# A change to a kernel

A Trainium2 kernel in Tile. Each change is traced through the code before it is run; then its result is given, and at the end why.

## The inputs

From the reference program:

~~~python
D_MODEL = 1024
BATCH = 1
SEQ = 256
DEPTH = 2
CHUNK = 64
EPS = 1e-6
ROPE_BASE = 10000.0
RET_HEADS = 4
RET_DIM = 128
RET_VDIM = 128
ATT_HEADS = 8
ATT_DIM = 64
ATT_LEFT_CHUNKS = 8
REL_CLIP = 128
REL_SIZE = CHUNK - 1 + REL_CLIP + 1
SB_HEADS = 16
SB_DIM = 64
SB_BLOCK = 128
N_EXPERTS = 16
N_GROUPS = 4
TOP_K = 2
D_EXPERT = 512
N_EVEN = (DEPTH + 1) // 2
N_ODD = DEPTH // 2
RET_W = RET_HEADS * RET_DIM
RET_VW = RET_HEADS * RET_VDIM
ATT_W = ATT_HEADS * ATT_DIM
EVEN_IN = 2 * RET_W + 2 * RET_VW + 3 * ATT_W
EVEN_MIX = RET_VW + ATT_W
EVEN_SPLITS = (RET_W, 2 * RET_W, 2 * RET_W + RET_VW, 2 * RET_W + 2 * RET_VW,
               2 * RET_W + 2 * RET_VW + ATT_W, 2 * RET_W + 2 * RET_VW + 2 * ATT_W)
SB_W = SB_HEADS * SB_DIM
ODD_IN = 3 * SB_W
HEAD_DIM = 64
ROPE_DIM = HEAD_DIM // 4
ROPE_THETA = 500000.0
Q_BLOCK = 128
FOX_HEADS = D_MODEL // (2 * HEAD_DIM)
NSA_HEADS = D_MODEL // (2 * HEAD_DIM)
NSA_KV_GROUPS = 2
NSA_HPG = NSA_HEADS // NSA_KV_GROUPS
def setup_inputs(seed=0):
    out = dict(first_inputs(seed))
    for name, value in second_inputs(seed + 1).items():
        if name != "x":
            out[name + "_2"] = value
    return out
def setup_inputs(seed=0):
    import zlib
    import numpy as np
    out = dict(_drawn_inputs(seed))
    spreads = {}
    factors = {'att_q_norm_g': 8.0,
     'att_k_norm_g': 3.837,
     'ev_cmp_pos_k_2': 29.431,
     'ev_cmp_pos_v_2': 4.089,
     'od_lambda_2': 8.0,
     'od_subln_g_2': 64.0,
     'att_rel_bias': 3.241}
    for name, (base, spread) in spreads.items():
        noise = np.random.default_rng([zlib.crc32(name.encode()), seed]).standard_normal(out[name].shape)
        drawn = base * np.exp(spread * noise) if base else spread * noise
        out[name] = __import__('jax').numpy.asarray(drawn.astype(out[name].dtype))
    for name, factor in factors.items():
        out[name] = (out[name] * factor).astype(out[name].dtype)
    return out
~~~

## The kernel

This version passes the check below. Parts that the changes do not touch are left out, as marked.

~~~python
import math
from collections import deque
from contextlib import ExitStack, contextmanager
import numpy as np
import concourse.bass as bass
import concourse.tile as tile
from concourse import mybir
from concourse._compat import with_exitstack
F32 = mybir.dt.float32
F32R = mybir.dt.float32r
BF16 = mybir.dt.bfloat16
I32 = mybir.dt.int32
# ... lines 13 to 17 left out
P = 128
# ... lines 19 to 52 left out
def shape_constants():
# ... lines 54 to 59 left out
    keep, ko = _pack([
# ... lines 61 to 67 left out
        ("before", np.tile(np.concatenate([np.arange(4)[None, :] > np.arange(4)[:, None],
                                           np.arange(4)[None, :] < np.arange(4)[:, None]], axis=1).reshape(1, 32), (P, 1))),
# ... lines 70 to 72 left out
        ("slots", np.tile(np.arange(1, 257), (P, 1))),
# ... lines 74 to 101 left out
    return {"keep": keep, "masks": masks, "first": first, "hot": np.ascontiguousarray(hot)}, ko, fo
class Net:
    def __init__(self, ctx, tc, I, C, ko, fo):
        self.tc, self.nc, self.I, self.C = tc, tc.nc, I, C
# ... lines 106 to 111 left out
        self.sp = en(tc.tile_pool(name="sp", bufs=2))
# ... lines 113 to 118 left out
        self.stream, self.split_units, self.raws, self.live, self.hold = deque(), deque(), {}, 0, False
# ... lines 120 to 135 left out
    def bank(self, shape, name="bk", dt=F32):
# ... lines 137 to 141 left out
        elif len(shape) == 4:
# ... lines 143 to 185 left out
    def plan_out(self, W, order=None):
# ... lines 187 to 208 left out
        I = self.I
# ... lines 210 to 395 left out
    def norm_cols(self, ps, hT, t, k0, A=None, B=None, act=None):
# ... lines 397 to 402 left out
        f = self.sp.tile([P, 4, P], F32, tag="e1", name="hTf")
# ... lines 404 to 447 left out
    def start(self):
        nc, I = self.nc, self.I
        self.kt = self.gp.tile([P, self.C["keep"].shape[1]], F32, name="kt")
# ... lines 451 to 462 left out
        cc = self.sp.tile([8, P], F32, tag="gt", name="cc")
        o, r, n = self.ko["inv2"]
        self.dma(cc, I["c"].rearrange("o (k p) -> (o k) p", p=P))
        self.dma(self.kt[:, 0:o + n], self.C["keep"][:, 0:o + n])
# ... lines 467 to 469 left out
    def biases(self):
        I = self.I
        v = self.sp.tile([P, P], F32, tag="e2", name="v1")
# ... lines 473 to 480 left out
    def vectors(self):
        nc, I = self.nc, self.I
        o = sum(self.ko["inv2"][::2])
        v2 = self.sp.tile([P, P], F32, tag="e2", name="v2")
        mk = self.sp.tile([P, 3 * P], F32, tag="e2", name="mk")
        small = lambda out, in_: self.tc.keep_in_program_order(nc.gpsimd.dma_start(out, in_))
        nc.vector.memset(v2, 0.0)
        self.dma(self.kt[:, o:], self.C["keep"][:, o:])
# ... lines 489 to 516 left out
    def ada(self, n):
        nc, I = self.nc, self.I
        for l, w, half in [self.ada_todo.popleft() for _ in range(n)]:
# ... lines 520 to 531 left out
            row = self.sp.tile([P, 512], F32, tag="gt", name="adarow")
# ... lines 533 to 555 left out
    def out_start(self, oT, W, ks, parts, order=None):
# ... lines 557 to 593 left out
    def add_gated(self, gate):
        V = self.nc.vector
        def done(t, ps):
            for c in range(2):
                tmp = self.sp.tile([P, 512], F32, tag="e2", name="gt2")
# ... lines 599 to 602 left out
    def post_norm(self, ps, t, gbc):
# ... lines 604 to 609 left out
        for c in range(2):
            tmp.append(self.sp.tile([P, 512], F32, tag="e2", name="gt2"))
# ... lines 612 to 626 left out
    def att_rows(self, ap, qT, kT, more=None, mask=None, scale=1.0, tag=""):
# ... lines 628 to 632 left out
        if more is not None:
            more(ps)
# ... lines 635 to 646 left out
    def p_T(self, ap, p, bufs=2):
# ... lines 648 to 659 left out
    def weights_rows(self, ap, qT, kT, more=None, mask=None, gate=None):
        V = self.nc.vector
        p, sm = self.att_rows(ap, qT, kT, more, mask)
# ... lines 663 to 676 left out
    def rel_setup(self):
        nc, I = self.nc, self.I
        hot = self.sp.tile([96, 2, 384], F32, tag="xn", name="hot", bufs=1)
        self.dma(hot, self.C["hot"].rearrange("(a p) u -> p a u", p=96))
        rb = self.sp.tile([8, 192], F32, tag="e2", name="rb")
# ... lines 682 to 686 left out
        rbT = self.sp.tile([96, 2, 8], F32, tag="gt", name="rbT")
# ... lines 688 to 691 left out
        ext = self.sp.tile([8, 384], F32, tag="gt", name="rbE")
# ... lines 693 to 695 left out
    def mixer0(self):
        nc, I = self.nc, self.I
        W = I["even_w_in"][0]
        fo = self.fo
        with self.phase("m0") as ap:
# ... lines 701 to 736 left out
            def rotated(dst):
                def evac(t, ps):
                    v = ps.rearrange("p (h two d) -> p h two d", h=4, two=2)
                    t1 = self.sp.tile([P, 4, 2, 64], F32, tag="e1", name="e1")
                    t2 = self.sp.tile([P, 4, 2, 64], F32, tag="e2", name="e2")
# ... lines 742 to 755 left out
            def normed(i, g, scale):
                def evac(t, ps):
                    sq = self.sp.tile([P, 512], F32, tag="e1", name="e1")
# ... lines 759 to 764 left out
                    qn = self.sp.tile([P, 8, 64], F32, tag="e2", name="e2")
# ... lines 766 to 801 left out
            for t in range(2):
                sq = self.sp.tile([P, 512], F32, tag="e1", name="e1")
# ... lines 804 to 807 left out
                g = self.sp.tile([P, 4, 128], F32, tag="e2", name="e2")
# ... lines 809 to 824 left out
            def scores(h):
# ... lines 826 to 828 left out
                def more(ps):
                    for i in range(2):
                        mm(ps[:, 0:128], anti, hk[:, i, 128:256], start=False, stop=False)
                        mm(ps[:, 128:384], anti, hk[:, i, :], start=False, stop=False)
                at[h] = self.weights_rows(ap, att["qk"][b:b + 64, 0, h // 2, :], att["qk"][b:b + 64, 1, h // 2, :], more, "chunk")
# ... lines 834 to 848 left out
    def moe(self, l):
        nc, I, tc = self.nc, self.I, self.tc
# ... lines 851 to 853 left out
        with self.phase(f"moe{l}", MOE_RING, True) as mp:
# ... lines 855 to 859 left out
            rwa = self.sp.tile([P, KD, NE], F32, tag="gt", name="rwa")
            rwh = mp.tile([P, KD, NE], F32R, name="rwh")
            rwl = mp.tile([P, KD, NE], F32R, name="rwl")
# ... lines 863 to 867 left out
            rb = mp.tile([NE, 1], F32, name="rb")
# ... lines 869 to 871 left out
            sc = mp.tile([P, 2, 16], F32, name="sc")
            xh = mp.tile([P, 2, D], F32R, name="xh")
            xl = mp.tile([P, 2, D], F32R, name="xl")
# ... lines 875 to 886 left out
            def scored(t):
                lg = self.sp.tile([NE, P], F32, tag="gt", name="lg")
                nc.scalar.activation(lg, pl[t], AF.Identity, bias=rb)
                self.tr(pt[:, t, :], lg)
                nc.scalar.activation(sc[:, t, :], pt[:, t, :], AF.Sigmoid)
            self.run(self.norm_tile(self.x, 0, xn, 0, hT, 0))
            logits(0)
            self.norm_rows(self.x, 1, xn, 1)
            for k0 in (0, 4):
                self.norm_cols(self.norm_turn(xn, 1, k0), hT, 1, k0)
            logits(1)
            scored(0)
            parts(0)
            parts(1)
            scored(1)
            sel = mp.tile([P, 2, 16], F32, name="sel")
            V.tensor_tensor(sel, sc, rbias.unsqueeze(1).to_broadcast([P, 2, 16]), op=ALU.add)
            def rank(val, n, nm):
                c = self.sp.tile([P, n, 4, 8], F32, tag="gt", name=nm + "c")
                own = val.unsqueeze(3).to_broadcast([P, n, 4, 4])
                other = val.unsqueeze(2).to_broadcast([P, n, 4, 4])
                V.tensor_tensor(c[:, :, :, 0:4], other, own, op=ALU.is_gt)
                V.tensor_tensor(c[:, :, :, 4:8], other, own, op=ALU.is_ge)
                m = self.k("before").rearrange("p (a b) -> p a b", a=4).unsqueeze(1).to_broadcast([P, n, 4, 8])
                V.tensor_tensor(c, c, m, op=ALU.mult)
                r = mp.tile([P, n, 4], F32, name=nm + "r")
                V.tensor_reduce(r, c, axis=AX.X, op=ALU.add)
                return r
            sel4 = sel.rearrange("p t (g e) -> p (t g) e", e=4)
            pair = mp.tile([P, 8, 6], F32, name="pair")
            V.tensor_tensor(pair[:, :, 0:3], sel4[:, :, 0:3], sel4[:, :, 1:4], op=ALU.add)
            V.tensor_tensor(pair[:, :, 3:5], sel4[:, :, 0:2], sel4[:, :, 2:4], op=ALU.add)
            V.tensor_tensor(pair[:, :, 5:6], sel4[:, :, 0:1], sel4[:, :, 3:4], op=ALU.add)
            gs = mp.tile([P, 2, 4], F32, name="gs")
            V.tensor_reduce(gs.rearrange("p t g -> p (t g)"), pair, axis=AX.X, op=ALU.max)
            re = rank(sel4, 8, "e")
            rg = rank(gs, 2, "g")
            V.tensor_scalar(re, re, 1.5, None, op0=ALU.is_lt)
            pick = mp.tile([P, 2, 16], BF16, name="pick")
            V.scalar_tensor_tensor(pick.rearrange("p t (g e) -> p (t g) e", e=4),
                                   rg.rearrange("p t g -> p (t g)").unsqueeze(2).to_broadcast([P, 8, 4]), 0.5, re,
                                   op0=ALU.is_lt, op1=ALU.mult)
            pr = self.bank([P, 2, 16], name="pr")
            ones = self.b16["ones"]
            mm(pr[:, 0, :], self.b16["lexc"], pick[:, 0, :], start=True, stop=True)
            mm(pr[:, 1, :], ones, pick[:, 0, :], start=True, stop=False)
            mm(pr[:, 1, :], self.b16["lexc"], pick[:, 1, :], start=False, stop=True)
            rk = mp.tile([P, 2, 16], F32, name="rk")
            V.scalar_tensor_tensor(rk, pr, 1.0, pick, op0=ALU.add, op1=ALU.mult)
            pc = self.bank([1, 16], name="pc")
            mm(pc, ones[:, 0:1], pick[:, 0, :], start=True, stop=False)
            mm(pc, ones[:, 0:1], pick[:, 1, :], start=False, stop=True)
            cnt = mp.tile([1, 8], F32, name="cnt")
            V.tensor_reduce(cnt, pc.rearrange("p (a b) -> p a b", b=2), axis=AX.X, op=ALU.max)
            V.tensor_tensor(cnt[:, 7:8], cnt[:, 0:1], cnt[:, 7:8], op=ALU.max)
            cnti = mp.tile([1, 8], I32, name="cnti")
            V.tensor_copy(cnti, cnt)
            cs = mp.tile([P, 2, 16], F32, name="cs")
            V.tensor_tensor(cs, sc, pick, op=ALU.mult)
            den = mp.tile([P, 2], F32, name="den")
            V.tensor_reduce(den, cs, axis=AX.X, op=ALU.add)
            V.reciprocal(den, den)
            V.tensor_tensor(cs, cs, den.unsqueeze(2).to_broadcast([P, 2, 16]), op=ALU.mult)
            ch = mp.tile([P, 2, 16], F32R, name="ch")
            cl = mp.tile([P, 2, 16], F32R, name="cl")
            self.split(cs, ch, cl)
            def hot(ps, c0, n):
                m = 2 * len(ps)
                oh = mp.tile([P, 2, m, n], F32R, tag=f"oh{m}", name="oh")
                io = slots[:, c0:c0 + n].unsqueeze(1).to_broadcast([P, m, n])
                for t in range(2):
                    e = rk[:, t, 2 * ps[0]:2 * ps[0] + m].unsqueeze(2).to_broadcast([P, m, n])
                    V.tensor_tensor(oh[:, t, :, :], e, io, op=ALU.is_equal)
                return oh.rearrange("p t e s -> p t (e s)")
            def gather(oh, hg):
                n = oh.shape[2]
                per = min(512 // n, 4)
                for b0 in range(0, KD, per):
                    ph = self.bank([P, per, n], name="ph")
                    for b in range(per):
                        for i, (t, xx) in enumerate(((0, xh), (0, xl), (1, xh), (1, xl))):
                            mm(ph[:, b, :], xx[:, t, 128 * (b0 + b):128 * (b0 + b) + 128], oh[:, t, :],
                               start=i == 0, stop=i == 3)
                    for b in range(per):
# ... lines 971 to 985 stand in the diff
                    e = 2 * p + i % 2
                    nc.scalar.copy(ws[m * i:m * i + m, :], pw[m * i:m * i + m, e:e + 1])
                return Sm, ws
            def up(p, W):
                if p % 2 == 0:
                    oh = hot((p, p + 1), 0, 64)
                    hg = self.sp.tile([P, KD, 256], F32, tag="xn", name="hg", bufs=1)
                    gather(oh, hg)
                    self.first = oh, hg
                oh, hg = self.first
                q = slice(128 * (p % 2), 128 * (p % 2) + 128)
                pg = self.bank([P, 512], name="pg")
                pu = self.bank([P, 512], name="pu")
                for w, pp in ((W[0], pg), (W[1], pu)):
                    for k in range(KD):
                        for j in range(2):
                            mm(pp[64 * j:64 * j + 64, :], hg[:, k, q][:, 64 * j:64 * j + 64], w[j][k // 4][:, k % 4, :],
                               start=k == 0, stop=k == KD - 1, tile_position=(0, 64 * j))
                Sm, ws = places([oh[:, t, q] for t in range(2)], p, 0)
                hd = self.sp.tile([P, 512], F32, tag="e1", name="hd")
                nc.scalar.activation(hd, pg, AF.Silu)
                V.tensor_tensor(hd, hd, pu, op=ALU.mult)
                pt = self.bank([P, 4, P], name="hT")
                for k in range(4):
                    self.tr(pt[:, k, :], hd[:, 128 * k:128 * k + 128])
                hidT = self.sp.tile([P, 4, P], F32, tag="e2", name="hidT")
                V.tensor_copy(hidT, pt)
                return hidT, Sm, ws
            def scatter(py, t, c, Sm, eh, el):
                mm(py, Sm, eh, start=True, stop=False)
                mm(py, Sm, el, start=False, stop=True)
                xs = self.x[:, t, 512 * c:512 * c + 512]
                V.tensor_tensor(xs, xs, py, op=ALU.add)
            def down(W, hidT, Sm, ws, last=False):
                eo = self.htp.tile([P, 4, 512], F32R, tag="hThi", name="eo")
                for c in range(2):
                    cs = slice(512 * c, 512 * c + 512)
                    po = self.bank([P, 512], name="po")
                    for k in range(4):
                        for j in range(2):
                            mm(po[64 * j:64 * j + 64, :], hidT[:, k, 64 * j:64 * j + 64],
                               W[2][j][k // 2][:, k % 2, cs], start=k == 0, stop=k == 3, tile_position=(0, 64 * j))
                    of = self.sp.tile([P, 512], F32, tag="gt", name="of")
                    V.scalar_tensor_tensor(of, po, ws, gate[:, cs], op0=ALU.mult, op1=ALU.mult)
                    self.split(of, eo[:, c, :], eo[:, 2 + c, :])
                    if last and c == 0:
                        self.table("natural_log_exp_and_others")
                if last:
                    self.split_ahead(PRE)
                for c in range(2):
# ... lines 1036 to 1042 stand in the diff
                pp = self.bank([P, 512], name="pgu")
                for gu in ((0, 1),) if W else ((0,), (1,)):
                    w = W[:2] if W else [weights(src, 512, p) if c in gu else None
                                         for c, src in enumerate(("exp_w_gate", "exp_w_up"))]
                    for k in range(KD):
                        for c in gu:
                            for j in range(2):
                                i = 2 * c + j
                                mm(pp[32 * i:32 * i + 32, :], hg[:, k, 32 * j:32 * j + 32], w[c][j][k // 4][:, k % 4, :],
# ... lines 1052 to 1066 stand in the diff
                    for i in range(4):
                        j, c = i % 2, i // 2
                        mm(po[32 * i:32 * i + 32, :], hidT[:, k, 32 * j:32 * j + 32],
                           w[j][k // 2][:, k % 2, 512 * c:512 * c + 512], start=k == 0, stop=k == 3,
                           tile_position=(0, 32 * i))
                of = self.sp.tile([P, 512], F32, tag="gt", name="of")
                for c in range(2):
                    h = slice(64 * c, 64 * c + 64)
                    V.scalar_tensor_tensor(of[h, :], po[h, :], ws[h, :], gate[h, 512 * c:512 * c + 512], op0=ALU.mult,
                                           op1=ALU.mult)
                eo = self.htp.tile([P, 4, 512], F32R, tag="hThi", name="eo")
                self.split(of, eo[:, 0, :], eo[:, 1, :])
                for c in range(2):
# ... lines 1080 to 1109 stand in the diff
        V, Sc = nc.vector, nc.scalar
        mm = nc.tensor.matmul
        with self.phase("m1") as ap:
            oT = ap.tile([P, KD, S], F32R, name="oTh"), ap.tile([P, KD, S], F32R, name="oTl")
            hT = self.norm_T(self.x, *self.scale_shift(1, 0))
            part = {}
            nuinc = ap.tile([P, P], F32R, name="nuinc")
            nones = ap.tile([P, P], F32R, name="nones")
            V.tensor_copy(nuinc, self.k("nuinc"))
            V.tensor_copy(nones, self.k("nones"))
            def dense(g):
                qT = ap.tile([P, 2, S], F32, tag="qT", name="qT", bufs=2)
                kT = ap.tile([P, 2, S], F32, tag="kT", name="kT", bufs=2)
                v = ap.tile([P, 2, 256], F32, tag="v", name="v", bufs=2)
                part[g] = qT, kT, v
                yield from self.lin_rows(hT, W[:, 2048 + 256 * g:2304 + 256 * g], lambda t, ps: self.copy(v[:, t, :], ps))
                yield from self.lin_cols(hT, W[:, 256 * g:256 * g + 256],
                                         lambda b, ps: Sc.activation(qT[:, b, :], ps, AF.Copy, scale=0.125))
                yield from self.lin_cols(hT, W[:, 1024 + 256 * g:1280 + 256 * g], lambda b, ps: self.copy(kT[:, b, :], ps))
            st = {}
            def scores(i):
                if i % 4 == 0:
                    self.drain()
                    if i < 12:
                        self.todo.append(dense(i // 4 + 1))
                    else:
                        self.todo.append(self.out_start(oT, I["odd_w_out"][0], 6, [(0, 0), (0, 1), (1, 0)]))
                b, m = 64 * (i % 2), i % 4 // 2
                qT, kT, _ = part[i // 4]
                q, k = qT[b:b + 64, m, :], kT[b:b + 64, m, :]
                z = self.bank([P, 384], name="z")
                mm(z[:, 0:256], k[:, 0:128], q, start=True, stop=False)
                mm(z[:, 256:384], k[:, 128:256], q[:, 128:256], start=False, stop=False)
                self.add_mask(z, "stick")
                u = ap.tile([P, 384], F32, tag="u", name="u", bufs=4)
                V.tensor_scalar(u, z, 60.0, None, op0=ALU.min)
                Sc.activation(u, u, AF.Exp)
                Sc.activation(u, u, AF.Ln, bias=1.0)
                V.tensor_tensor(u, u, z, op=ALU.max)
                uh = ap.tile([P, 384], F32R, tag="uh", name="uh", bufs=3)
                ul = ap.tile([P, 384], F32R, tag="ul", name="ul", bufs=3)
                self.split(u, uh, ul)
                st[i] = z, uh, ul
            def sums(i):
                z, *us = st[i]
                for u in us:
                    mm(z[:, 0:256], nuinc, u[:, 0:256], start=False, stop=False, skip_group_check=True)
                    mm(z[:, 128:256], nones, u[:, 256:384], start=False, stop=False, skip_group_check=True)
                    mm(z[:, 256:384], nuinc, u[:, 256:384], start=False, stop=u is us[1], skip_group_check=True)
                a = ap.tile([P, 384], F32, tag="a", name="a", bufs=3)
                Sc.activation(a, z, AF.Exp)
                st[i] = a
            def out(i):
                b, a = 64 * (i % 2), st[i]
                if i % 2 == 0:
                    st["o"] = self.bank([P, 256], name="so")
                o, v = st["o"], part[i // 4][2]
                vs = slice(64 * (i % 4), 64 * (i % 4) + 64)
                mm(o[b:b + 64, :], v[:, 0, vs], a[:, 0:256], start=True, stop=False, tile_position=(0, b))
                mm(o[b:b + 64, 128:256], v[:, 1, vs], a[:, 256:384], start=False, stop=True, tile_position=(0, b))
                if i % 2:
                    Sc.copy(oT[0][:, i // 2, :], o)
                    V.tensor_tensor(oT[1][:, i // 2, :], o, oT[0][:, i // 2, :].bitcast(F32), op=ALU.subtract)
                    self.ready = i // 2 + 1
            self.along(self.ada(8), ADA1)
            self.run(dense(0))
            self.flush()
            self.pipe(16, (scores, sums, out), 1)
            self.drain()
            self.settle()
            self.out_end(self.add_gated(self.gate[1, 2]))
    def rope_setup(self):
        nc = self.nc
        V = nc.vector
        with self.tc.tile_pool(name="rp", bufs=1) as rp:
            pi = rp.tile([P, 2], I32, name="pi")
            nc.scalar.dma_start(pi, self.I["positions_2"].rearrange("o (t p) -> p (o t)", p=P))
            pf = rp.tile([P, 2], F32, name="pf")
            V.tensor_copy(pf, pi)
            ang = rp.tile([P, 2, 8], F32, name="ang")
# ... lines 1190 to 1214 left out
    def rope_rows(self, view, t, nh):
# ... lines 1216 to 1218 left out
        a = self.sp.tile([P, 4, nh, 8], F32, tag="e2", name="rope")
# ... lines 1220 to 1225 left out
    def mixer2(self):
        nc, I = self.nc, self.I
        V, Sc, G = nc.vector, nc.scalar, nc.gpsimd
        mm = nc.tensor.matmul
        W = I["ev_w_in_2"][0]
        with self.phase("m2") as ap:
# ... lines 1232 to 1250 left out
            def rows(c0, n, more=None):
                def evac(t, ps):
                    self.copy(R[:, t, c0 - 1536:c0 - 1536 + n], ps)
                    if more is not None:
                        more(t)
# ... lines 1256 to 1271 left out
            def prepared(t):
# ... lines 1273 to 1276 left out
                qs = self.sp.tile([P, 4, 2, 64], F32, tag="gt", name="qs")
# ... lines 1278 to 1310 left out
            def compressed():
# ... lines 1312 to 1315 left out
                pp = self.bank([P, 2, 16], name="posT")
                for i in range(2):
                    self.tr(pp[:, i, :], pos[:, i, :])
                V.tensor_copy(posT, pp)
                for i, (nm, c0) in enumerate((("k", 520), ("v", 648))):
# ... lines 1321 to 1326 left out
                    Y[nm] = self.sp.tile([P, 16, 2, 16], F32, tag="e1", name="Y")
# ... lines 1328 to 1339 left out
                for nm in "kv":
# ... lines 1341 to 1346 left out
                    part.append(self.sp.tile([P, P], F32, tag="e2", name="cpart"))
# ... lines 1348 to 1370 left out
                rep = self.sp.tile([P, 2, 4, 16], F32, tag="e2", name="rep")
# ... lines 1372 to 1430 left out
            def scores(h):
# ... lines 1432 to 1437 left out
                def more(ps):
                    sel = selr[:, h:h + 1].to_broadcast([72, P])
                    mm(ps[:, 0:128], sel, fall[:, 0:128], start=False, stop=False)
                    mm(ps[:, 128:384], sel, fall[:, 0:256], start=False, stop=False)
                at[h] = self.weights_rows(ap, fx["qk"][b:b + 64, 0, h // 2, :], fx["qk"][b:b + 64, 1, h // 2, :], more)
# ... lines 1443 to 1465 left out
    def mixer3(self):
        nc, I = self.nc, self.I
        V, Sc, G = nc.vector, nc.scalar, nc.gpsimd
        mm = nc.tensor.matmul
        W = I["od_w_in_2"][0]
        lam_init = 0.8 - 0.6 * math.exp(-0.3 * 1)
        with self.phase("m3") as ap:
# ... lines 1473 to 1487 left out
            def dense(g):
# ... lines 1489 to 1492 left out
                def rotated(dst, sc):
                    def evac(t, ps):
                        rows = self.sp.tile([P, 256], F32, tag="e1", name="e1")
# ... lines 1496 to 1570 left out
    def cross(self, l):
        nc, I = self.nc, self.I
        V, Sc = nc.vector, nc.scalar
        mm = nc.tensor.matmul
        with self.phase(f"ca{l}") as ap:
# ... lines 1576 to 1614 left out
            for t in range(2):
                oo = self.sp.tile([P, 512], F32, tag="e1", name="e1")
# ... lines 1617 to 1622 left out
    def ffn(self, l):
        nc, I = self.nc, self.I
        V, Sc = nc.vector, nc.scalar
        mm = nc.tensor.matmul
        with self.phase(f"ff{l}", 2) as ap:
# ... lines 1628 to 1632 left out
            def up(f):
                pp = self.bank([P, 2, 256], name="pgu")
                for i, W in enumerate((wg, wu)):
                    wh, wl = self.unit(W)
                    for k in range(KD):
                        self.mm3(pp[:, i, :], (wh[:, k, :], wl[:, k, :]), (hi[:, k, :], lo[:, k, :]), k == 0, k == KD - 1)
                    self.free()
                g = ap.tile([P, 256], F32, tag="g", name="g", bufs=2)
                Sc.activation(g, pp[:, 0, :], AF.Silu)
                V.tensor_tensor(g, g, pp[:, 1, :], op=ALU.mult)
# ... lines 1643 to 1646 left out
            def down(f, t):
                if t == 0:
                    act[f] += self.unit(wd)
                gh, gl, wh, wl = act[f]
                ts = slice(128 * t, 128 * t + 128)
                for c in range(2):
                    cs = slice(512 * c, 512 * c + 512)
                    self.mm3(y[t][c], (gh[:, ts], gl[:, ts]), (wh[:, 0, cs], wl[:, 0, cs]), f == 0, f == nf - 1)
                if t:
                    self.free()
            late = nf - 3
            for f in range(nf + 1):
                if f < nf:
                    up(f)
                if f:
                    down(f - 1, 0)
                    if f - 1 < late:
                        down(f - 1, 1)
            self.post_norm(y[0], 0, gbc)
            self.hold = True
            for f in range(late, nf):
                down(f, 1)
            self.post_norm(y[1], 1, gbc)
@with_exitstack
def tile_net(ctx, tc, I, C, ko, fo, out, stages=None):
    nc = tc.nc
    net = Net(ctx, tc, I, C, ko, fo)
    on = lambda s: stages is None or s in stages
# ... lines 1675 to 1691 left out
    elif on("moe1"):
# ... lines 1693 to 1719 left out
    arrays, I = {}, {}
# ... lines 1721 to 1723 left out
        I[name] = nc.dram_tensor(f"in_{name}", a.shape, mybir.dt.from_np(a.dtype), kind="ExternalInput").ap()
# ... lines 1725 to 1734 left out
~~~

## The check

Each version is built for the chip and then run in the instruction-level simulator with its race detector on. The run must end, and the outputs must be finite and agree with the reference within bounds. A version can fail by a data race, a semaphore race, a deadlock, NaN or inf, wrong values, a read of memory that it has not written, or a refusal by the build. The simulator fills memory that was never written with NaN and refuses most reads of bytes that still belong to an earlier tile. Tile gives a tile its slot at its first write; tiles of one tag take their slots in the order in which the code first writes them, while other ready work may be reordered; a deadlock over slots is found when the kernel is built. The race detector takes semaphore waits and drains, with what follows from them, as order. Queue order serves between TensorE's matmuls and transposes, except in the row-tile case below; on another engine it does not order a compute instruction's write after an earlier compute instruction's read, whatever the distance. It also counts as data races, when nothing orders them, two engines on one PSUM bank and 32-partition quadrant, reads included; two matmuls from different row tiles of one tiling mode into one bank and quadrant; and two Pool instructions in which different Q7 cores both read or both write the same 16 partitions, the cores being counted from each operand's start partition. A wait on an engine's compute instruction covers its earlier compute instructions. Most reads of SBUF or PSUM bytes last written under another tensor's name are refused, padding included.

## Change 1, to the kernel above

~~~diff
--- before.py
+++ after.py
@@ -971,15 +971,19 @@
                         k = b0 + b
                         nc.scalar.activation(hg[:, k, :], ph[:, b, :], AF.Identity,
                                              scale=A[:, k:k + 1], bias=B[:, k:k + 1])
-            def places(oh, p, r):
+            def places(oh, p, r, keep=True):
                 pS = self.bank([P, 256], name="pS")
                 pw = self.bank([P, 16], name="pw")
                 for t in range(2):
                     self.tr(pS[:, 128 * t:128 * t + 128], oh[t].bitcast(F32))
                     mm(pw, oh[t], ch[:, t, :], start=t == 0, stop=False)
                     mm(pw, oh[t], cl[:, t, :], start=False, stop=t == 1)
-                Sm = mp.tile([P, 256], F32R, tag="Sma" if r else "Sm", name="Sm", bufs=1 if r else 2)
-                ws = mp.tile([P, 1], F32, tag="wsa" if r else "ws", name="ws", bufs=1 if r else 2)
+                if keep:
+                    Sm = mp.tile([P, 256], F32R, tag="Sm", name="Sm", bufs=3)
+                    ws = mp.tile([P, 1], F32, tag="ws", name="ws", bufs=3)
+                else:
+                    Sm = self.sp.tile([P, 256], F32R, tag="e1", name="Sma")
+                    ws = mp.tile([P, 1], F32, tag="wsa", name="wsa")
                 nc.scalar.copy(Sm, pS)
                 m = 32 if r else 64
                 for i in range(P // m):
@@ -1036,7 +1040,7 @@
                     for t in range(2):
                         scatter(self.bank([P, 512], name="py"), t, c, Sm[:, 128 * t:128 * t + 128],
                                 eo[:, c, :], eo[:, 2 + c, :])
-            def more(p, r, W):
+            def more_up(p, r, W, hidT, keep):
                 oh = hot((p,), 32 + 32 * r, 32)
                 hg = self.sp.tile([P, KD, 64], F32, tag="e1", name="hga")
                 gather(oh, hg)
@@ -1052,15 +1056,16 @@
                                    start=k == 0, stop=k == KD - 1, tile_position=(0, 32 * i))
                 twice = self.sp.tile([P, 2, 2, 64], F32R, tag="gt", name="ohd")
                 V.tensor_copy(twice, oh.unsqueeze(2).to_broadcast([P, 2, 2, 64]))
-                Sm, ws = places([twice[:, t].rearrange("p c s -> p (c s)") for t in range(2)], p, r)
+                Sm, ws = places([twice[:, t].rearrange("p c s -> p (c s)") for t in range(2)], p, r, keep)
                 hd = self.sp.tile([P, 512], F32, tag="gt", name="hda")
                 nc.scalar.copy(hd, pp)
                 pt = self.bank([P, 4, P], name="hT")
                 for k in range(4):
                     self.tr(pt[:, k, :], hd[:, 128 * k:128 * k + 128])
-                hidT = self.sp.tile([P, 4, 64], F32, tag="gt", name="hidTa")
                 nc.scalar.activation(hidT, pt[:, :, 0:64], AF.Silu)
                 V.tensor_tensor(hidT, hidT, pt[:, :, 64:128], op=ALU.mult)
+                return Sm, ws
+            def more_down(p, W, hidT, Sm, ws):
                 po = self.bank([P, 512], name="po")
                 w = W[2] if W else weights("exp_w_down", 256, p)
                 for k in range(4):
@@ -1080,30 +1085,39 @@
                     h = slice(64 * c, 64 * c + 64)
                     for t in range(2):
                         scatter(self.bank([P, 512], name="py"), t, c, Sm[h, 128 * t:128 * t + 128], eo[h, 0, :], eo[h, 1, :])
+            def rounds(p, r, W):
+                if r < 7:
+                    with tc.If(count > 32 + 32 * r):
+                        for pp, w in ((p, W), (0, None))[:1 + (p == 7)]:
+                            hidT = self.sp.tile([P, 4, 64], F32, tag="gt", name="hidTa")
+                            Sm, ws = more_up(pp, r, w, hidT, False)
+                            more_down(pp, w, hidT, Sm, ws)
+                        rounds(p, r + 1, W)
             engines = (mybir.EngineType.PE, mybir.EngineType.DVE, mybir.EngineType.Activation)
             def weights(src, step, p):
                 return [[self.load(w[k0:k0 + step, :]) for k0 in range(0, w.shape[0], step)]
                         for w in (I[src][l, 2 * p], I[src][l, 2 * p + 1])]
-            def again(p, r):
-                if r < 7:
-                    with tc.If(count > 32 + 32 * r):
-                        more(p, r, W)
-                        if p == 7:
-                            more(0, r, None)
-                        again(p, r + 1)
             for p in range(8):
                 W = [weights("exp_w_gate", 512, p), weights("exp_w_up", 512, p), weights("exp_w_down", 256, p)]
                 if p:
                     count = nc.values_load(cnti[0:1, p:p + 1], min_val=0, max_val=S,
                                            engines=engines + (mybir.EngineType.SP,) * (p == 7))
                 own = up(p, W)
-                if p == 7:
+                if p == 0:
+                    down(W, *own)
+                elif p < 7:
+                    hidT = self.sp.tile([P, 4, 64], F32, tag="e2", name="hidTb")
+                    with tc.If(count > 64):
+                        Sm, ws = more_up(p, 1, W, hidT, True)
+                        rounds(p, 2, W)
+                    down(W, *own)
+                    with tc.If(count > 64):
+                        more_down(p, W, hidT, Sm, ws)
+                else:
                     self.turn, self.nload = [self.ring] * RING, 0
-                if p:
-                    again(p, 1)
-                if p == 7:
+                    rounds(p, 1, W)
                     self.resume()
-                down(W, *own, p == 7)
+                    down(W, *own, True)
     def mixer1(self):
         nc, I = self.nc, self.I
         W = I["odd_w_in"][0]
~~~

### Trace

1. Hunks in order.
 - `places` gains `keep=True`. The kept form takes `Sm`/`ws` from `mp` with `bufs=3`; the other takes `Sma` from `sp` tag `e1` and `wsa` from `mp`.
 - `more` is cut into `more_up` (gather, gate/up matmuls, places, transposes, silu into a passed-in `hidT`) and `more_down` (down matmuls, `of`, `eo`, scatter).
 - `again` becomes `rounds`, which allocates `hidTa` from `gt`.
 - In the expert loop, p = 1..6 run round 1's first half in one `tc.If(count > 64)`, then `down`, then `more_down` in a second `tc.If(count > 64)`. `hidTb` comes from `sp` tag `e2`. p = 0 and p = 7 are written out.

2. Are all slots still served once?
 - Old: `again(p, 1)` tested `count > 64` and took slots 64..95 (`hot((p,), 32 + 32 * r, 32)`, r = 1).
 - New, p = 3 with count 110: `up` takes 0..63, `more_up(p, 1, ...)` takes 64..95, and `rounds(3, 2, W)` tests 110 > 96 and takes 96..127. `rounds(3, 3)` tests 110 > 128 and stops. The second If adds slots 64..95.
 - Last possible round: r = 6 gives slots 224..255, and r = 7 ends the recursion, as before.
 - For p = 7, `((p, W), (0, None))[:1 + (p == 7)]` gives both pairs, and `cnt[7]` is the max of counts 0 and 7. For p < 7 it gives one pair.
 - p = 0 has no count of its own and only calls `down`. Coverage is unchanged; only the order of the additions into `self.x` differs.

3. Do names resolve? `rounds` reads `count` late from the enclosing function, and it is assigned for p ≥ 1 before any call. `weights` is defined after `rounds` and `more_down` but before the loop runs. Inside `more_down`, `W` and `p` are parameters, and `hidT`, `Sm`, `ws` are passed in. `own` is `(hidT, Sm, ws)`, so `down(W, *own, True)` sets `last`. Nothing dangling.

4. Is the second If safe on the same `count`? Between the two Ifs for one p there is no `values_load`. The bodies run the same instructions as the old body, so the engines are those in `engines`; with `W` given, `w = W[2] if W else ...` issues no load. SP is added only for p = 7, where `weights(...)` is called for expert pair 0. That condition is kept. Both Ifs test the same register against 64, so the reader runs exactly when the writer ran.

5. Who writes `hidTb`, `Sm`, `ws` before `more_down` reads them? `hidTb` is written whole by `nc.scalar.activation(hidT, pt[:, :, 0:64], AF.Silu)`, shape [128, 4, 64], then multiplied in place. `Sm` is written by `nc.scalar.copy(Sm, pS)` over all 256 columns, and both transposes fill `pS`. `ws`: m = 64 if r = 0, else 32; with r = 1 four copies cover partitions 0, 32, 64, 96 up to 127. All three keep their names. If the first If is not taken, the reader is not taken either, so no stale read follows.

6. Can `down` or the nested rounds overwrite the kept tiles between the Ifs? The nested rounds pass `keep=False`, so they write `Sma` in `e1` and `wsa`, never `Sm`/`ws`. Their `hidTa` is in `gt`, not `e2`. `down` first-writes `eo`, `of` (`gt`) and PSUM banks. The kept tiles hold their slots until their last readers, so the question closes on tags.

7. Slots of `e2`, two buffers. p = 1: `up` writes its `hidT` (slot A); the first If writes `hidTb` (slot B); `down` frees A; the second If frees B. p = 2: `up` takes a freed slot, and `hidTb` needs another, free once p = 1's second If has read it. That reader needs nothing from p = 2. p = 6 is the same; p = 7 uses only one. No cycle.

8. Slots of `Sm`/`ws`, three buffers. First writes run up0, up1, more1, up2, more2, ... At up2, up0 has been released by `down` at p = 0. At more2, up1 is released by `down` at p = 1. At most two belong to one p, so three suffice.

9. Slots of `e1`, two buffers. `up` has `hd`, whose last readers are the transposes in `up`. A nested round writes `hga`, read by the gate/up matmuls, then `Sma`, read by the scatters. The next round's `hga` can take the first slot, and its `Sma` the slot whose scatters come earlier in code. At p = 7, pair 0 repeats that. Nothing waits on a later instruction.

10. Slots of `gt`, two buffers. `ohd` is written, then `hda`; `hidTa` is requested earlier but first written by the silu, after the `places` reads of `ohd`. So it takes `ohd`'s slot. `of` takes `hda`'s, whose transposes are past. Does calling `tile()` before `ohd` hurt? No: the slot comes with the first write.

11. Weights: `W[2]` is now held past `down` into the second If. The loads of p + 1 wait for it at worst, and the second If needs none of those loads. The ring's size and `self.load` are left out, but the wait points backward only. `W[0]`/`W[1]` already had their last readers inside an If.

12. Space: `Sm` 2 + `Sma` 1 of 1 KiB become 3 of 1 KiB. `ws` 2 + `wsa` 1 become 3 + 1, one padded small tile more. `Sma` (1 KiB) fits `e1` (`hga` is 2 KiB) and `hidTb` (1 KiB) fits `e2` (`hidT` is 2 KiB). Growth is negligible, though the total is not printed.

13. Operand legality and PSUM: `Sma` is F32R beside F32R `eo` in the scatter, as `Sm` was. Row and column tiles of the matmuls are unchanged: `po[32 * i:32 * i + 32]` uses column tiles of one row position, and each scatter has its own bank. The Trainium skill's PSUM page makes engines on one bank and quadrant collide; silu and multiply on `pt` are ordered by `hidT` itself, and `pS`/`pw` reads follow the matmuls through tile dependencies. No PSUM tile lives across the two Ifs.

14. One construction is new: `Sm`, `ws` and `hidTb` get their slot inside one If and are last read inside another. Does anything make that illegal? The pools are opened outside both Ifs, dependencies go by tile accesses, and outside tiles such as `W[0]` already had their last readers inside an If. The Trainium skill does not say how a slot taken in an If is carried out, so some doubt stays.

15. Weighing: no fault was followed to a failure. The riskiest new access is the read of `hidTb`, `Sm` and `ws` in the second If. It closes through the identical `tc.If(count > 64)` around `Sm, ws = more_up(p, 1, W, hidT, True)` and the separate tags used by `rounds(p, 2, W)`. The forecast is a pass, with residual risk in slots crossing conditional blocks.

Verdict before the run: it passes the check (chance of passing: 77 in 100).

### Result

The version passed the check.

## Why change 1 passed

A near version deadlocked:

~~~text
DeadlockException: Deadlock detected!
Tile Sm_2306 (needed by I-2215, BassTileConditionalBlock from kernel.py::1086) is waiting for a slot of tag 'Sma' of pool 'moe0' (bufs=1); all of that tag's slots are held by Sm_2199.
If the tiles on a line above must be live at the same time, raise bufs= for their tag or give some of them another tag.
  line 1741, in kernel: with tile.TileContext(nc, schedule_with_timeline_sim=True) as tc:
~~~

From that version to this one:

~~~diff
--- before.py
+++ after.py
@@ -972,5 +972,5 @@
                         nc.scalar.activation(hg[:, k, :], ph[:, b, :], AF.Identity,
                                              scale=A[:, k:k + 1], bias=B[:, k:k + 1])
-            def places(oh, p, r):
+            def places(oh, p, r, keep=True):
                 pS = self.bank([P, 256], name="pS")
                 pw = self.bank([P, 16], name="pw")
@@ -979,6 +979,10 @@
                     mm(pw, oh[t], ch[:, t, :], start=t == 0, stop=False)
                     mm(pw, oh[t], cl[:, t, :], start=False, stop=t == 1)
-                Sm = mp.tile([P, 256], F32R, tag="Sma" if r else "Sm", name="Sm", bufs=1 if r else 2)
-                ws = mp.tile([P, 1], F32, tag="wsa" if r else "ws", name="ws", bufs=1 if r else 2)
+                if keep:
+                    Sm = mp.tile([P, 256], F32R, tag="Sm", name="Sm", bufs=3)
+                    ws = mp.tile([P, 1], F32, tag="ws", name="ws", bufs=3)
+                else:
+                    Sm = self.sp.tile([P, 256], F32R, tag="e1", name="Sma")
+                    ws = mp.tile([P, 1], F32, tag="wsa", name="wsa")
                 nc.scalar.copy(Sm, pS)
                 m = 32 if r else 64
@@ -1037,5 +1041,5 @@
                         scatter(self.bank([P, 512], name="py"), t, c, Sm[:, 128 * t:128 * t + 128],
                                 eo[:, c, :], eo[:, 2 + c, :])
-            def more_up(p, r, W, hidT):
+            def more_up(p, r, W, hidT, keep):
                 oh = hot((p,), 32 + 32 * r, 32)
                 hg = self.sp.tile([P, KD, 64], F32, tag="e1", name="hga")
@@ -1053,5 +1057,5 @@
                 twice = self.sp.tile([P, 2, 2, 64], F32R, tag="gt", name="ohd")
                 V.tensor_copy(twice, oh.unsqueeze(2).to_broadcast([P, 2, 2, 64]))
-                Sm, ws = places([twice[:, t].rearrange("p c s -> p (c s)") for t in range(2)], p, r)
+                Sm, ws = places([twice[:, t].rearrange("p c s -> p (c s)") for t in range(2)], p, r, keep)
                 hd = self.sp.tile([P, 512], F32, tag="gt", name="hda")
                 nc.scalar.copy(hd, pp)
@@ -1087,5 +1091,5 @@
                         for pp, w in ((p, W), (0, None))[:1 + (p == 7)]:
                             hidT = self.sp.tile([P, 4, 64], F32, tag="gt", name="hidTa")
-                            Sm, ws = more_up(pp, r, w, hidT)
+                            Sm, ws = more_up(pp, r, w, hidT, False)
                             more_down(pp, w, hidT, Sm, ws)
                         rounds(p, r + 1, W)
@@ -1105,5 +1109,5 @@
                     hidT = self.sp.tile([P, 4, 64], F32, tag="e2", name="hidTb")
                     with tc.If(count > 64):
-                        Sm, ws = more_up(p, 1, W, hidT)
+                        Sm, ws = more_up(p, 1, W, hidT, True)
                         rounds(p, 2, W)
                     down(W, *own)
~~~

The risk is the split itself: round 1's `Sm` and `ws` must live from the first `tc.If(count > 64)`, past `down(W, *own)`, to `more_down` in the second. Meanwhile `rounds(p, 2, W)`, inside the first, makes its own pair. The original `more` scattered before `again(p, r + 1)` ran, so one `Sma` slot sufficed there.

The near version split the rounds but kept `tag="Sma" if r else "Sm"` with `bufs=1 if r else 2`. Round 1 took the only slot, and the nested conditional block needed it before the second If could release it. The message says this: `Sm_2306`, needed by a `BassTileConditionalBlock`, waits for tag 'Sma' (bufs=1), held by `Sm_2199`, likely round 1's tile. `wsa` had the same one-slot shape behind it.

Here `more_up(p, 1, W, hidT, True)` takes `Sm`/`ws` with `bufs=3`, while `rounds` passes `False` and gets `e1` and `wsa`, released by its own `more_down` before the next round. The message fits the rule that a slot is not freed while a reader of its tile is still to come. Three `Sm` slots hold p's `up` and round 1 tiles plus one more, each released by `down` or the second If.

On a chip. No chip run of this version is shown, and a pass in the simulator leaves that open.

The trace in hindsight. Step 6 decided it: nested rounds use `e1` and `wsa`, never `Sm`/`ws`; step 8 adds the three-slot count. It framed the danger chiefly as overwriting, where the near run shows a wait for a slot. The numbers recount: r = 6 takes 224..255, `Sm` is 1 KiB, `hga` 2 KiB, `hidTb` 1 KiB. The result settles step 14's doubt, for this build, about a tile first written in one If and last read in another, and step 12's unprinted total. Step 11 rested on the left-out `self.load` and ring, and said so. Step 12's single `wsa` assumes the pool's unprinted default.

To carry over. When a split carries a tile out of one conditional block into a later one, count the slots of its tag against every tile of that tag still held or first written between its own first write and the later block, nested rounds included.
